# A change to a kernel

A Trainium2 kernel in Tile. Each change is traced through the code before it is run; then its result is given, and at the end why.

## The inputs

From the reference program:

~~~python
D_MODEL = 1024
BATCH = 1
SEQ = 2048
DEPTH = 1
CTX_LEN = 256
GRID_W = 64
EXPAND = 2
D_MIX = EXPAND * D_MODEL
D_S5 = D_MIX // 2
D_LRU = D_MIX - D_S5
S5_GROUP = 16
S5_GROUPS = D_S5 // S5_GROUP
S5_STATE = 64
LRU_HEADS = 16
LRU_HEAD_DIM = D_LRU // LRU_HEADS
LRU_C = 8.0
CONV_W = 4
CONV_PAD = (1, 2)
N_DIR = 2
EPS = 1e-6
kernel_name = "hybrid_s5_rglru_prefix_block"
~~~

The reference program's inputs, by name, type and shape:

~~~text
x: float32 [1, 2048, 1024]
c: float32 [1, 1024]
ctx: float32 [1, 256, 1024]
c_ctx: float32 [1024]
w_mod: float32 [1, 1024, 3072]
b_mod: float32 [1, 3072]
norm_g: float32 [1, 1024]
w_in: float32 [1, 1024, 4096]
s5_a_re: float32 [1, 2, 64, 64]
s5_a_im: float32 [1, 2, 64, 64]
s5_log_step: float32 [1, 2, 64]
s5_b_re: float32 [1, 2, 64, 64, 16]
s5_b_im: float32 [1, 2, 64, 64, 16]
s5_c_re: float32 [1, 2, 64, 16, 64]
s5_c_im: float32 [1, 2, 64, 16, 64]
s5_d: float32 [1, 1024]
s5_w_glu: float32 [1, 1024, 1024]
s5_b_glu: float32 [1, 1024]
lru_conv_w: float32 [1, 4, 1024]
lru_conv_b: float32 [1, 1024]
lru_w_a: float32 [1, 2, 16, 64, 64]
lru_b_a: float32 [1, 2, 1024]
lru_w_x: float32 [1, 2, 16, 64, 64]
lru_b_x: float32 [1, 2, 1024]
lru_lam: float32 [1, 2, 1024]
w_out: float32 [1, 2048, 1024]
final_g: float32 [1024]
~~~

## The kernel

This version passes the check below. Parts that the changes do not touch are left out, as marked.

~~~python
import math
from contextlib import ExitStack
from itertools import chain, islice
import concourse.bass as bass
import concourse.tile as tile
from concourse import mybir
from concourse.masks import make_identity
F32 = mybir.dt.float32
F32R = mybir.dt.float32r
AF = mybir.ActivationFunctionType
ALU = mybir.AluOpType
PSUM = bass.MemoryType.PSUM
DRAM = bass.MemoryType.DRAM
P = 128
D = 1024
KT = 8
L = 2048
LC = 256
ROWS = 32
EPS = 1e-6
G = 64
NCH = 144
T = 16
TWO_PI = 2.0 * math.pi
def merge(main, *sides):
    acc = [0.0] * len(sides)
    for _ in main:
        for i, (gen, rate) in enumerate(sides):
            acc[i] += rate
            while acc[i] >= 1.0:
                acc[i] -= 1.0
                next(gen, None)
RT = {}
def drain(gen):
    if gen is not None:
        for _ in gen:
            pass
class Block:
    def __init__(self, tc, ios):
        self.tc, self.nc = tc, tc.nc
        self.io = ios
    def constants(self, cp):
        nc, io = self.nc, self.io
        self.ident = cp.tile([P, P], F32, name="ident")
        make_identity(nc, self.ident)
        self.eps = cp.tile([P, 1], F32, name="eps")
        nc.vector.memset(self.eps, EPS)
        self.col = {}
    def columns(self, cp, tmp, rows, eng, silu=False):
        nc = self.nc
        n = sum(k for _, k in rows)
        st = tmp.tile([P, P], F32, tag="vst", bufs=2, name="vst")
# ... lines 53 to 58 left out
        ps = self.psT.tile([P, 512], F32, tag="t", name="psv")
        nc.tensor.transpose(ps[:, :n], st[:n, :], self.ident[:n, :n])
        ct = cp.tile([P, n], F32, name=f"vcol{n}")
        nc.vector.tensor_copy(out=ct, in_=ps[:, :n])
        off = 0
        for name, k in rows:
            self.col[name] = ct[:, off:off + k]
            off += k
    def vectors(self, cp, tmp):
        self.columns(cp, tmp, [("norm_g", 8), ("b_mod", 24), ("lru_conv_w", 32), ("lru_conv_b", 8), ("lru_b_a", 16),
                               ("lru_b_x", 16), ("lru_lam", 16), ("s5_b_glu", 8)], self.nc.gpsimd)
    def flat(self, name):
        ap = self.io[name]
        nd = len(ap.shape)
        if nd == 1:
            return ap
        names = " ".join("abcdef"[:nd])
        return ap.rearrange(f"{names} -> ({names})")
    def lam_consts(self, cp, tmp):
        nc, v = self.nc, self.nc.vector
        lam = self.col["lru_lam"]
        t = lambda n: tmp.tile([P, 16], F32, name=n)
        ab, z, s, s2, acc, mx = (t(n) for n in ("lab", "lz", "ls", "ls2", "lacc", "lmx"))
# ... lines 82 to 95 left out
        self.c8h = cp.tile([P, 16], F32, name="c8h")
        self.nc8 = cp.tile([P, 16], F32, name="nc8")
        v.tensor_scalar(out=self.c8h, in0=acc, scalar1=4.0, scalar2=None, op0=ALU.mult)
        v.tensor_scalar(out=self.nc8, in0=acc, scalar1=-8.0, scalar2=None, op0=ALU.mult)
    def adaln(self, cp, tmp):
        nc, v = self.nc, self.nc.vector
        wm = self.io["w_mod"].rearrange("o (k p) n -> p (o k) n", p=P)
        sc = self.cond = cp.tile([P, KT, 2], F32, name="cond")
        v.tensor_copy(out=sc[:, :, 0], in_=self.col["c"])
        v.tensor_copy(out=sc[:, :, 1], in_=self.col["c_ctx"])
        ps2 = self.psG.tile([P, 512], F32, tag="g", name="psm2")
        pm = ps2[:, :32].rearrange("p (j s) -> p j s", s=2)
        prev = None
        for ch in range(9):
            row = None
            if ch < 8:
                w = tmp.tile([P, KT, 256], F32, tag="wmod", bufs=3, name="wmod")
                nc.sync.dma_start(out=w, in_=wm[:, :, ch * 256:(ch + 1) * 256])
                ps = self.psM.tile([P, 512], F32, tag="mm", name="psm")
                for k in range(KT):
                    nc.tensor.matmul(ps[0:2, :256], lhsT=sc[:, k, :], rhs=w[:, k, :], start=(k == 0), stop=(k == KT - 1))
                row = tmp.tile([2, 256], F32, tag="modrow", bufs=2, name="modrow")
# ... lines 118 to 123 left out
        self.ga = cp.tile([P, 2, KT], F32, name="ga")
        self.sh = cp.tile([P, 2, KT], F32, name="sh")
        bm = self.col["b_mod"]
        for s in range(2):
            v.tensor_add(out=self.sh[:, s, :], in0=pm[:, 0:8, s], in1=bm[:, 0:8])
            v.tensor_add(out=self.ga[:, s, :], in0=pm[:, 8:16, s], in1=bm[:, 8:16])
            v.scalar_tensor_tensor(out=self.ga[:, s, :], in0=self.ga[:, s, :], scalar=1.0,
                                   in1=self.col["norm_g"], op0=ALU.add, op1=ALU.mult)
    def gate_row(self, pool, tmp):
        nc, v = self.nc, self.nc.vector
        wm = self.io["w_mod"].rearrange("o (k p) n -> p (o k) n", p=P)
        self.gt = pool.tile([P, D], F32, name="gt")
        ones = tmp.tile([1, P], F32, name="ones")
        row = tmp.tile([1, D], F32, name="gtrow")
        v.memset(ones, 1.0)
        nc.sync.dma_start(out=row, in_=self.io["b_mod"][0:1, 2 * D:3 * D])
        for n in range(8):
            w = self.wp.tile([P, KT, P], F32, tag="wraw", bufs=2, name="wgt")
            nc.sync.dma_start(out=w, in_=wm[:, :, 2 * D + n * P:2 * D + (n + 1) * P])
            ps = self.psT.tile([P, 512], F32, tag="t", name="psg")
            for k in range(KT):
                nc.tensor.matmul(ps[0:1, :P], lhsT=self.cond[:, k, 0:1], rhs=w[:, k, :],
                                 start=(k == 0), stop=(k == KT - 1))
            yield
            sl = slice(n * P, (n + 1) * P)
            v.tensor_add(out=row[:, sl], in0=ps[0:1, :P], in1=row[:, sl])
        for n in range(2):
            sl = slice(n * 512, (n + 1) * 512)
            ps = self.psT.tile([P, 512], F32, tag="t", name="psg2")
            nc.tensor.matmul(ps, lhsT=ones, rhs=row[:, sl], start=True, stop=True)
            nc.scalar.copy(out=self.gt[:, sl], in_=ps)
            yield
    def xhat(self, tmp, new, srcs, s, act):
        nc, v = self.nc, self.nc.vector
        n = len(srcs)
        xs = []
        rs = tmp.tile([P, 4], F32, tag="rs", bufs=3, name="rs")
        for i, src in enumerate(srcs):
            x = tmp.tile([P, D], F32, tag="xrow", bufs=6 if not act else 4, name="xrow")
            src(x)
            sq = tmp.tile([P, D], mybir.dt.bfloat16, tag="xf", bufs=2, name="sq")
            nc.scalar.activation(out=sq, in_=x, func=AF.Square, accum_out=rs[:, i:i + 1])
            xs.append(x)
        nc.scalar.activation(out=rs[:, :n], in_=rs[:, :n], func=AF.Sqrt, scale=1.0 / D, bias=self.eps)
        v.reciprocal(out=rs[:, :n], in_=rs[:, :n])
        for i, x in enumerate(xs):
            if act:
                nc.scalar.activation(out=x, in_=x, func=AF.Copy, scale=rs[:, i:i + 1])
            else:
                v.tensor_scalar(out=x, in0=x, scalar1=rs[:, i:i + 1], scalar2=None, op0=ALU.mult)
        yield
        w = n * P
        hi, lo = new()
        for k in range(KT):
            ps = self.psT.tile([P, 512], F32, tag="t", name="pst")
            for i in range(n):
                nc.tensor.transpose(ps[:, i * P:(i + 1) * P], xs[i][:, k * P:(k + 1) * P], self.ident)
            xf = tmp.tile([P, 512], F32, tag="xf", bufs=2, name="xf")
            nc.scalar.activation(out=xf[:, :w], in_=ps[:, :w], func=AF.Identity, bias=self.sh[:, s, k:k + 1],
                                 scale=self.ga[:, s, k:k + 1])
            if act:
                nc.scalar.copy(out=hi[:, k, :w], in_=xf[:, :w])
            else:
                v.tensor_copy(out=hi[:, k, :w], in_=xf[:, :w])
            v.tensor_sub(out=lo[:, k, :w], in0=xf[:, :w], in1=hi[:, k, :w])
            if k % 4 == 3:
                yield
    def xrows(self, q, i):
        def load(t):
            xv = self.io["x"].rearrange("o (r c) d -> c (o r) d", c=64)
            self.nc.sync.dma_start(out=t, in_=xv[16 * q + 4 * i:16 * q + 4 * i + 4])
        return load
    def ctxrows(self, i):
        def load(t):
            self.nc.sync.dma_start(out=t, in_=self.io["ctx"][0, i * P:(i + 1) * P, :])
        return load
    def wblock(self, pool, src, copy):
        nc = self.nc
        lo = pool.tile([P, KT, P], F32R, tag="wlo", bufs=2, name="wlo")
        hi = pool.tile([P, KT, P], F32R, tag="whi", bufs=2, name="whi")
        raw = pool.tile([P, KT, P], F32, tag="wraw", bufs=2, name="wraw")
        nc.sync.dma_start(out=raw, in_=src)
        copy(out=hi, in_=raw)
        nc.vector.tensor_sub(out=lo, in0=raw, in1=hi)
        return hi, lo
    def mm3(self, ps, whi, wlo, xhi, xlo, kt=KT):
        nc = self.nc
        for k in range(kt):
            nc.tensor.matmul(ps, lhsT=whi(k), rhs=xhi(k), start=(k == 0), stop=False)
            nc.tensor.matmul(ps, lhsT=whi(k), rhs=xlo(k), start=False, stop=False)
            nc.tensor.matmul(ps, lhsT=wlo(k), rhs=xhi(k), start=False, stop=(k == kt - 1))
    def projections(self, half, kinds):
        nc = self.nc
        win = self.io["w_in"].rearrange("o (k p) n -> p (o k) n", p=P)
        base = {"u_s5": 0, "g_s5": D, "u_lru": 2 * D, "g_lru": 3 * D}
        def weights(kind, b):
            cs = base[kind] + b * P
            return self.wblock(self.wp, win[:, :, cs:cs + P], nc.vector.tensor_copy if half else nc.scalar.copy)
        blocks = [(kind, b) for group in kinds for b in range(8) for kind in group]
        w = weights(*blocks[0])
        for i, (kind, b) in enumerate(blocks):
            whi, wlo = w
            tiles = [2 * half, 2 * half + 1]
            if half == 0 and kind[0] == "u":
                tiles = ["c"] + tiles
            r = slice(b * P, (b + 1) * P)
            if kind == "u_s5":
                off = 16 if half == 0 else 0
                st = self.stp.tile([P, T, 64 + off], F32, tag="st4", bufs=2, name="zst")
            elif kind == "g_s5":
                st = self.stp.tile([P, T, 64], F32, tag="st4", bufs=2, name="gst")
            for tl in tiles:
                n = 256 if tl == "c" else 512
                xh, xl = self.xh[tl]
                ps = self.psM.tile([P, 512], F32, tag="mm", name="pp")
                self.mm3(ps[:, :n], lambda k: whi[:, k, :], lambda k: wlo[:, k, :],
                         lambda k: xh[:, k, :n], lambda k: xl[:, k, :n])
                if kind in ("u_lru", "g_lru"):
                    o = self.stp.tile([P, 512], F32, tag="st2", bufs=3, name="ust")
                    if kind == "u_lru":
                        nc.scalar.copy(out=o[:, :n], in_=ps[:, :n])
                        pos = 0 if tl == "c" else LC + tl * 512
                        nc.scalar.dma_start(out=self.U[r, pos:pos + n], in_=o[:, :n])
                    else:
                        nc.scalar.activation(out=o, in_=ps, func=AF.Silu)
                        nc.scalar.dma_start(out=self.GL[r, tl * 512:tl * 512 + 512], in_=o)
                elif kind == "u_s5":
                    if tl == "c":
                        nc.scalar.copy(out=st[:, ::-1, 0:16], in_=ps[:, :256].rearrange("p (c j) -> p j c", j=T))
                    else:
                        o = off + (tl % 2) * 32
                        nc.scalar.copy(out=st[:, ::-1, o:o + 32], in_=ps.rearrange("p (j r) -> p j r", j=T))
                else:
                    o = (tl % 2) * 32
                    nc.scalar.activation(out=st[:, :, o:o + 32], in_=ps.rearrange("p (j r) -> p j r", j=T),
                                         func=AF.Silu)
                if tl == tiles[0] and i + 1 < len(blocks):
                    w = weights(*blocks[i + 1])
                yield
            if kind == "u_s5":
                cs = slice(80, NCH) if half else slice(0, 80)
                for kt in range(2):
                    nc.sync.dma_start(out=self.ZU[kt, r, :, cs], in_=st[:, kt * 8:kt * 8 + 8, :])
            elif kind == "g_s5":
                nc.scalar.dma_start(out=self.GS[half][r], in_=st)
    def lru_weights(self, lp, b):
        nc = self.nc
        gw = lp.tile([P, 2, 2, P], F32, tag="gw", bufs=2, name="gw")
        nc.gpsimd.memset(gw[0:64, :, :, 64:128], 0.0)
        nc.gpsimd.memset(gw[64:128, :, :, 0:64], 0.0)
        for w, name in enumerate(("lru_w_a", "lru_w_x")):
            for e in range(2):
                src = self.io[name][0, :, 2 * b + e].rearrange("d i j -> i d j")
                nc.sync.dma_start(out=gw[e * 64:(e + 1) * 64, :, w, e * 64:(e + 1) * 64], in_=src)
        return gw
    def lru(self, lp):
        nc, v = self.nc, self.nc.vector
        X0 = LC + 3
        N = X0 + L
        tl_x = [(X0 + i * 512, 512) for i in range(4)]
        cw, cb = self.col["lru_conv_w"], self.col["lru_conv_b"]
        c_, x_ = slice(0, LC), slice(X0, N)
        rows = lambda b: slice(b * P, (b + 1) * P)
        def load(b):
            gw = self.lru_weights(lp, b)
            ut = lp.tile([P, N + 3], F32, tag="ut", bufs=1, name="ut")
            nc.gpsimd.memset(ut[:, 0:1], 0.0)
            nc.gpsimd.memset(ut[:, LC + 1:LC + 4], 0.0)
            nc.gpsimd.memset(ut[:, N + 1:N + 3], 0.0)
            nc.sync.dma_start(out=ut[:, 1:1 + LC], in_=self.U[rows(b), 0:LC])
            nc.sync.dma_start(out=ut[:, X0 + 1:X0 + 1 + L], in_=self.U[rows(b), LC:])
            return gw, ut
        def conv(b, ut):
            xc = lp.tile([P, N], F32, tag="xc", bufs=1, name="xc")
            nc.scalar.activation(out=xc, in_=ut[:, 1:1 + N], func=AF.Identity, bias=cb[:, b:b + 1],
                                 scale=cw[:, 8 + b:9 + b])
            for k in (0, 2, 3):
                v.scalar_tensor_tensor(out=xc, in0=ut[:, k:k + N], scalar=cw[:, k * 8 + b:k * 8 + b + 1],
                                       in1=xc, op0=ALU.mult, op1=ALU.add)
            return xc
        def gates(b, d, gw, xc):
            rr = lp.tile([P, N], F32, tag="rr", bufs=2, name="rr")
            gi = lp.tile([P, N], F32, tag="gi", bufs=3, name="gi")
            bias = [self.col[n][:, d * 8 + b:d * 8 + b + 1] for n in ("lru_b_a", "lru_b_x")]
            for o, n in [(0, X0)] + (tl_x if d == 0 else tl_x[::-1]):
                for w, dst in ((0, rr), (1, gi)):
                    ps = self.psG.tile([P, 512], F32, tag="g", name="pg")
                    nc.tensor.matmul(ps[:, :n], lhsT=gw[:, d, w, :], rhs=xc[:, o:o + n], start=True, stop=True)
                    nc.scalar.activation(out=dst[:, o:o + n], in_=ps[:, :n], func=AF.Sigmoid, bias=bias[w])
                yield rr, gi
        def decay(b, d, rr):
            aa = lp.tile([P, N], F32, tag="aa", bufs=2, name="aa")
            dc = slice(d * 8 + b, d * 8 + b + 1)
            nc.scalar.activation(out=aa, in_=rr, func=AF.Exp, scale=self.nc8[:, dc])
            nc.scalar.activation(out=rr, in_=rr, func=AF.Tanh, scale=self.c8h[:, dc])
            return aa
        def root(rr):
            nc.scalar.activation(out=rr, in_=rr, func=AF.Sqrt)
        def inject(rr, gi, aa):
            v.scalar_tensor_tensor(out=rr, in0=aa, scalar=1.0, in1=rr, op0=ALU.add, op1=ALU.mult)
            v.tensor_mul(out=gi, in0=gi, in1=rr)
        def scan(d, gi, aa):
            f = (lambda t, s: t[:, s]) if d == 0 else (lambda t, s: t[:, s][:, ::-1])
            init = gi[:, LC - 1:LC] if d == 0 else gi[:, 0:1]
            v.tensor_tensor_scan(out=f(gi, c_), data0=f(aa, c_), data1=f(gi, c_), initial=0.0,
                                 op0=ALU.mult, op1=ALU.add)
            v.tensor_tensor_scan(out=f(gi, x_), data0=f(aa, x_), data1=f(gi, x_), initial=init,
                                 op0=ALU.mult, op1=ALU.add)
        gw, ut = load(0)
        xc = conv(0, ut)
        yield from range(10)
        for b in range(8):
            if b < 7:
                gw2, ut = load(b + 1)
            for rf, gf in gates(b, 0, gw, xc):
                yield
            af = decay(b, 0, rf)
            v.tensor_mul(out=gf, in0=gf, in1=xc)
            yield from range(5)
            root(rf)
            yield from range(3)
            for i, (rb, gb) in enumerate(gates(b, 1, gw, xc)):
                yield
                if i == 1:
                    inject(rf, gf, af)
                if i == 4:
                    scan(0, gf, af)
            ab = decay(b, 1, rb)
            v.tensor_mul(out=gb, in0=gb, in1=xc)
            yield from range(5)
            if b < 7:
                gw, xc = gw2, conv(b + 1, ut)
            root(rb)
            yield from range(7)
            inject(rb, gb, ab)
            scan(1, gb, ab)
            v.tensor_add(out=gb[:, x_], in0=gb[:, x_], in1=gf[:, x_])
            yo = lp.tile([P, T, 4, ROWS], F32, tag="rr", bufs=2, name="yo")
            for q in range(4):
                g = lp.tile([P, 512], F32, tag="gl", bufs=2, name="gl")
                nc.sync.dma_start(out=g, in_=self.GL[rows(b), q * 512:(q + 1) * 512])
                v.tensor_mul(out=yo[:, :, q, :],
                             in0=gb[:, X0 + q * 512:X0 + (q + 1) * 512].rearrange("p (j r) -> p j r", j=T),
                             in1=g.rearrange("p (j r) -> p j r", j=T))
            nc.gpsimd.dma_start(out=self.YL[rows(b), :], in_=yo.rearrange("p j q r -> p (j q r)"))
            yield
    def s5_params(self, sp, tmp):
        nc, v = self.nc, self.nc.vector
        S, B3 = [P, G], [P, G, T]
        tt = lambda n: tmp.tile(S, F32, tag="prm_" + n, bufs=1, name="prm_" + n)
        raw = {}
        for nm in ("s5_a_re", "s5_a_im"):
            st = tmp.tile([G, 2, 64], F32, tag="prm_st", bufs=2, name="prm_st")
            nc.sync.dma_start(out=st, in_=self.io[nm][0].rearrange("d g n -> g d n"))
            ps = self.psT.tile([P, 512], F32, tag="t", name="psp")
# ... lines 379 to 392 left out
        MAGIC = 12582912.0
# ... lines 394 to 407 left out
        self.PR = sp.tile([P, G, T], F32, name="PR")
        self.PI = sp.tile([P, G, T], F32, name="PI")
        QR = tmp.tile([P, T + 1, G], F32, name="QR")
        QI = tmp.tile([P, T + 1, G], F32, name="QI")
# ... lines 412 to 415 left out
        ta = tmp.tile([P, 8, G], F32, name="ta")
# ... lines 417 to 431 left out
        self.A16 = self.cp.tile([P, 2, 2, G], F32, name="A16")
# ... lines 433 to 437 left out
        cR, cI, a1R, a1I = (sp.tile(S, F32, name=n) for n in ("cR", "cI", "a1R", "a1I"))
# ... lines 439 to 456 left out
        self.CE = sp.tile([P, 3] + B3[1:], F32, name="CE")
        self.WE = sp.tile([P, G, 3, T], F32, name="WE")
        bR, bI = self.WE[:, :, 0], self.WE[:, :, 1]
        for nm, t in (("s5_b_re", bR), ("s5_b_im", bI)):
            for d in range(2):
                nc.sync.dma_start(out=t[d * 64:(d + 1) * 64], in_=self.io[nm][0, d].rearrange("g n h -> n g h"))
        for nm, q, sign in (("s5_c_re", 0, 1.0), ("s5_c_im", 1, -1.0)):
            tv = self.CE[:, q].rearrange("p (a b) h -> p a (b h)", b=8)
            for half in range(2):
                st = self.stp.tile([P, 512], F32, tag="st2", bufs=3, name="cst").rearrange(
                    "p (a d n) -> p a d n", a=4, d=2)
                for d in range(2):
                    src = self.io[nm][0, d, half * 32:(half + 1) * 32].rearrange("(a b) h n -> (b h) a n", b=8)
                    nc.sync.dma_start(out=st[:, :, d, :], in_=src)
                ps = self.psG.tile([P, 512], F32, tag="g", name="psc")
                for a in range(4):
# ... lines 473 to 476 left out
        self.BR, self.BI = sp.tile(B3, F32, name="BR"), sp.tile(B3, F32, name="BI")
        def cmul(oR, oI, sR, sI, xR, xI, t):
            sR, sI = (s.unsqueeze(2).to_broadcast(B3) for s in (sR, sI))
            v.tensor_mul(out=oR, in0=xR, in1=sR)
            v.tensor_mul(out=t, in0=xI, in1=sI)
            v.tensor_sub(out=oR, in0=oR, in1=t)
            v.tensor_mul(out=oI, in0=xI, in1=sR)
            v.tensor_mul(out=t, in0=xR, in1=sI)
            v.tensor_add(out=oI, in0=oI, in1=t)
# ... lines 486 to 490 left out
    def s5_tables(self, tp):
        nc, v = self.nc, self.nc.vector
        bb = [tp.tile([P, 2, 2, 2, T], F32, name=f"bblk{i}") for i in range(3)]
        for t in bb:
            v.memset(t, 0.0)
        def product(o, sh, pR, pI, x, xsw):
            t = tp.tile(sh, F32, tag="ot", bufs=1, name="ot")
            v.tensor_mul(out=o, in0=pR, in1=x)
            v.tensor_mul(out=t, in0=pI, in1=xsw)
            v.tensor_add(out=o, in0=o, in1=t)
        def outputs(gq):
            E = tp.tile([P, 2, 4, T, T], F32, tag="E", bufs=2, name="E")
            gs = slice(4 * gq, 4 * gq + 4)
            sh = [P, 4, T, T]
            pR, pI = (p[:, gs, :].unsqueeze(3).to_broadcast(sh) for p in (self.PR, self.PI))
            for c in range(2):
                x, xsw = (self.CE[:, i, gs, :].unsqueeze(2).to_broadcast(sh) for i in (c, c + 1))
                product(E[:, c], sh, pR, pI, x, xsw)
            nc.gpsimd.dma_start(out=self.ED[gq], in_=E.rearrange("p c g i h -> p (c g i h)"))
            return E
        def inputs(gp, W, kt):
            gs = slice(2 * gp, 2 * gp + 2)
            sh = [P, 2, 2 * T, 8]
            pR, pI = (p[:, gs, kt * 8:kt * 8 + 8].unsqueeze(2).to_broadcast(sh) for p in (self.PR, self.PI))
            x, xsw = (self.WE[:, gs, i:i + 2, :].rearrange("p g c h -> p g (c h)").unsqueeze(3).to_broadcast(sh)
                      for i in (1, 0))
            product(W[:, kt].rearrange("p g c h j -> p g (c h) j"), sh, pR, pI, x, xsw)
        def transposed(gp, W):
            Wt = tp.tile([P, 2, 2, 2, P], F32, tag="Wt", bufs=2, name="Wt")
            for g in range(2):
                ps = self.psT.tile([P, 512], F32, tag="t", name="psw")
# ... lines 522 to 530 left out
        def masked(gp):
            gs = slice(2 * gp, 2 * gp + 2)
            blk = bb[gp % 3]
            for c, src in ((0, self.BR), (1, self.BI)):
                for d in range(2):
                    nc.scalar.copy(out=blk[d * 64:(d + 1) * 64, c, :, d, :], in_=src[d * 64:(d + 1) * 64, gs, :])
            return blk
        def lags(E, blk):
            ps = self.psG.tile([P, 512], F32, tag="g", name="psk")
            pk = ps[:, :128].rearrange("p (a g d h) -> p a g d h", a=2, g=2, d=2)
            for a in range(2):
                for g in range(2):
                    for c in range(2):
                        nc.tensor.matmul(pk[:, a, g], lhsT=E[:, c, g, a * 8:a * 8 + 8, :].rearrange("p i h -> p (i h)"),
                                         rhs=blk[:, c, g], start=(c == 0), stop=(c == 1))
            return pk
        def keep(gp, pk, kt_sb):
            q = (gp % 2) * 2
            for a in range(2):
                v.tensor_copy(out=kt_sb[:, a, :, q:q + 2, :], in_=pk[:, a].rearrange("p g d h -> p d g h"))
        def rows(kt_sb):
            ps = self.psG.tile([P, 512], F32, tag="g", name="psk2")
            for a in range(2):
                nc.tensor.transpose(ps[:, a * P:(a + 1) * P], kt_sb[:, a].rearrange("p d g h -> p (d g h)"), self.ident)
            z = ps[0:64, 256:272]
            lag0 = lambda a, d: kt_sb[:, a, d].rearrange("p g h -> p (g h)")
            nc.tensor.matmul(z, lhsT=lag0(0, 0), rhs=self.ident[:, 0:16], start=True, stop=False)
            nc.tensor.matmul(z, lhsT=lag0(1, 1), rhs=self.ident[:, 112:128], start=False, stop=True)
            kk = self.stp.tile([P, 512], F32, tag="st2", bufs=3, name="kk")[:, :256]
            nc.scalar.copy(out=kk, in_=ps[:, :256])
            return z, kk
        def store(g0, z, kk):
            k0 = tp.tile([64, T], F32, tag="k0", bufs=2, name="k0")
            v.scalar_tensor_tensor(out=k0, in0=self.dmask, scalar=self.d64[:, g0 // 4:g0 // 4 + 1], in1=z,
                                   op0=ALU.mult, op1=ALU.add)
            kd = self.KD[g0:g0 + 4]
            nc.gpsimd.dma_start(out=kd[:, :, 0:15, :].rearrange("g h l k -> (g h) (l k)"), in_=kk[64:128, 0:240])
            nc.gpsimd.dma_start(out=kd[:, :, 16:31, :].rearrange("g h l k -> (g h) (l k)"), in_=kk[0:64, 16:256])
            nc.gpsimd.dma_start(out=kd[:, :, 15, :].rearrange("g h k -> (g h) k"), in_=k0)
        kt_sb = last = quad = None
        made = {}
        for gp in range(G // 2 + 3):
# ... lines 573 to 583 left out
            if gp < G // 2:
# ... lines 585 to 587 left out
                E = E4[:, :, gp % 2 * 2:gp % 2 * 2 + 2]
            yield
            if pg >= 0 and pg < G // 2:
                if pg % 2 == 0:
                    kt_sb = tp.tile([P, 2, 2, 4, T], F32, tag="kts", bufs=2, name="kts")
# ... lines 593 to 595 left out
            if gp < G // 2:
                W = tp.tile([P, 2, 2, 2, T, 8], F32, tag="W", bufs=3, name="W")
# ... lines 598 to 603 left out
    def s5_skip(self, cp, tmp):
        nc, v = self.nc, self.nc.vector
        st = tmp.tile([16, 64], F32, name="dst")
        nc.sync.dma_start(out=st, in_=self.flat("s5_d").rearrange("(a b) -> a b", b=64))
        ps = self.psT.tile([P, 512], F32, tag="t", name="psd")
        nc.tensor.transpose(ps[:64, :16], st, self.ident[:16, :16])
        self.d64 = cp.tile([64, 16], F32, name="d64")
        v.tensor_copy(out=self.d64, in_=ps[:64, :16])
        self.dmask = cp.tile([64, T], F32, name="dmask")
        v.tensor_reduce(out=self.dmask, in_=self.ident[0:64, 0:64].rearrange("p (g h) -> p h g", h=T),
                        axis=mybir.AxisListType.X, op=ALU.add)
    def s5_inputs(self, gp, zt, hb):
        nc = self.nc
        for gl in range(32):
            g = hb * 32 + gl
            gi = gl % 2
            if gi == 0:
                u = self.load_u(gp, g)
                w = gp.tile([P, 2, 2, 2, P], F32, tag="t2", bufs=2, name="wt")
                nc.sync.dma_start(out=w.rearrange("p g k c m -> p g (k c m)"),
                                  in_=self.WD[g:g + 2].rearrange("g p a -> p g a"))
            ps = self.psM.tile([P, 512], F32, tag="mm", name="pw")
            pw = ps[:, :2 * NCH].rearrange("p (c n) -> p c n", c=2)
            for c in range(2):
                for kt in range(2):
                    nc.tensor.matmul(pw[:, c, :], lhsT=w[:, gi, kt, c, :], rhs=u[:, kt, gi, :],
                                     start=(kt == 0), stop=(kt == 1))
            z = zt[:, :, gl, :]
            nc.scalar.copy(out=z[0:64, :, 1:17], in_=pw[0:64, :, 0:16])
            nc.scalar.copy(out=z[64:128, :, 1:17][:, :, ::-1], in_=pw[64:128, :, 0:16])
            src = pw[:, :, 16:].rearrange("p c (q r) -> p c q r", q=4)
            nc.scalar.copy(out=z[0:64, :, 17:145].rearrange("p c (r q) -> p c q r", q=4), in_=src[0:64])
            nc.scalar.copy(out=z[64:128, :, 17:145][:, :, ::-1].rearrange("p c (r q) -> p c q r", q=4),
                           in_=src[64:128])
            yield
    def load_u(self, gp, g):
        nc = self.nc
        u = gp.tile([P, 2, 2, NCH], F32, tag="u", bufs=3, name="u")
        for kt in range(2):
            src = self.ZU[kt, g * 16:(g + 2) * 16].rearrange("(g h) j c -> (h j) g c", g=2)
            nc.sync.dma_start(out=u[:, kt], in_=src)
        return u
    def s5_scan(self, sp, zt, hb):
# ... lines 647 to 650 left out
        for s in range(NCH):
            cur, nxt = zt[:, :, :, s], zt[:, :, :, s + 1]
            p1 = sp.tile([P, 2, 32], F32, tag=f"p1{hb}", bufs=2, name="p1")
            p2 = sp.tile([P, 2, 32], F32, tag=f"p2{hb}", bufs=2, name="p2")
# ... lines 655 to 659 left out
    def s5_outputs(self, gp, zt, hb):
        nc = self.nc
        for gl in range(32):
            g = hb * 32 + gl
            gi = gl % 2
            if gi == 0:
                u = self.load_u(gp, g)
                e = gp.tile([P, 2, 2, T, T], F32, tag="t2", bufs=2, name="et")
                src = self.ED[g // 4].rearrange("p (c a) -> p c a", c=2)[:, :, g % 4 * 256:g % 4 * 256 + 512]
                nc.sync.dma_start(out=e.rearrange("p c g j h -> p c (g j h)"), in_=src)
                ps = self.psM.tile([P, 512], F32, tag="mm", name="py")
                py = ps.rearrange("p (g a n) -> p g a n", g=2, a=2)
            m = gp.tile([P, 2, T, T], F32, tag="mt", bufs=3, name="mt")
# ... lines 673 to 676 left out
            h = gp.tile([P, 2, P], F32, tag="h", bufs=2, name="h")
# ... lines 678 to 688 left out
            if gi == 1:
                y = gp.tile([P, 4, P], F32, tag="y", bufs=2, name="y")
# ... lines 691 to 694 left out
    def wfull(self, pool, rp, src, tag, out, gate=False):
        nc = self.nc
        hi = pool.tile([P, KT, D], F32R, tag=tag + "hi", bufs=1, name=tag + "hi")
        lo = pool.tile([P, KT, D], F32R, tag=tag + "lo", bufs=1, name=tag + "lo")
        out += [hi, lo]
        for k in range(KT):
            raw = rp.tile([P, D], F32, tag="wfraw", bufs=1, name="wfraw")
            nc.sync.dma_start(out=raw, in_=src[k * P:(k + 1) * P, :])
            if gate:
                nc.vector.tensor_mul(out=raw, in0=raw, in1=self.gt)
            nc.scalar.copy(out=hi[:, k, :], in_=raw)
            nc.vector.tensor_sub(out=lo[:, k, :], in0=raw, in1=hi[:, k, :])
            yield
    def tok_rows(self, ap, j):
        return ap.rearrange("(r q j) d -> j q r d", q=4, j=T)[j]
    def out_lru(self, op, wl):
        nc, v = self.nc, self.nc.vector
        whi, wlo = wl
        x = self.io["x"].rearrange("o t d -> (o t) d")
        for j in range(T):
            hi, lo = self.split_rows(op, "yl", self.YL.rearrange("(b p) t -> p b t", p=P)[:, :, j * P:(j + 1) * P], P)
            ht = op.tile([P, D], F32, tag="hres", bufs=2, name="hres")
            nc.sync.dma_start(out=ht, in_=self.tok_rows(x, j))
            self.out_tile(op, hi, lo, whi, wlo, ht)
            nc.gpsimd.dma_start(out=self.HP[j], in_=ht)
            yield
    def split_rows(self, op, tag, src, n):
        nc = self.nc
        raw = op.tile([P, KT, n], F32, tag=tag + "r", bufs=1, name=tag + "r")
        hi = op.tile([P, KT, n], F32R, tag=tag + "h", bufs=2, name=tag + "h")
        lo = op.tile([P, KT, n], F32R, tag=tag + "l", bufs=2, name=tag + "l")
        nc.sync.dma_start(out=raw, in_=src)
        nc.scalar.copy(out=hi, in_=raw)
        nc.vector.tensor_sub(out=lo, in0=raw, in1=hi)
        return hi, lo
    def out_tile(self, op, hi, lo, whi, wlo, ht):
        v = self.nc.vector
        for n in range(2):
            cs = slice(n * 512, (n + 1) * 512)
            ps = self.psM.tile([P, 512], F32, tag="mm", name="po")
            self.mm3(ps, lambda k: hi[:, k, :], lambda k: lo[:, k, :],
                     lambda k: whi[:, k, cs], lambda k: wlo[:, k, cs])
            v.tensor_add(out=ht[:, cs], in0=ps, in1=ht[:, cs])
    def glu(self, op, wg):
# ... lines 739 to 741 left out
        ZD = self.ZD.rearrange("(b p) j c -> p b (j c)", p=P)
        N = 256
        def load(jp):
            y = op.tile([P, KT, N], F32, tag="y3", bufs=3, name="y3")
            for b in range(8):
                for j in range(2):
                    nc.sync.dma_start(out=y[:, b, j * P:(j + 1) * P], in_=self.YT[b * 8:(b + 1) * 8, jp * 2 + j])
            return y
        nxt = self.split(op, load(0))
        for jp in range(8):
            y, yh, yl = nxt
            gs = op.tile([P, 2, KT, 2, 64], F32, tag="gs", bufs=1, name="gs")
# ... lines 754 to 756 left out
            for b in range(8):
                ps = self.psM.tile([P, 512], F32, tag="mm", name="pgl")
# ... lines 759 to 763 left out
                sg = op.tile([P, N], F32, tag="sg", bufs=2, name="sg")
# ... lines 765 to 773 left out
    def split(self, op, y):
        yh = op.tile([P, KT, 256], F32R, tag="yh", bufs=2, name="yh")
        yl = op.tile([P, KT, 256], F32R, tag="yl", bufs=2, name="yl")
        for h in range(2):
            hs = slice(h * 4, h * 4 + 4)
            self.nc.scalar.copy(out=yh[:, hs], in_=y[:, hs])
            self.nc.vector.tensor_sub(out=yl[:, hs], in0=y[:, hs], in1=yh[:, hs])
        return y, yh, yl
    def tail(self, op, hp, ws):
        nc, v = self.nc, self.nc.vector
        whi, wlo = ws
        fg = hp.tile([P, D], F32, name="fg")
        nc.sync.dma_start(out=fg, in_=self.flat("final_g").unsqueeze(0).to_broadcast([P, D]))
        out = self.io["out"].rearrange("o t d -> (o t) d")
        ZD = self.ZD.rearrange("(b p) j c -> p b (j c)", p=P)
        def load(jp):
            y = op.tile([P, KT, 256], F32, tag="y3", bufs=3, name="y3")
            nc.sync.dma_start(out=y, in_=ZD[:, :, jp * 256:(jp + 1) * 256])
            return y
        def rows(j):
            ht = hp.tile([P, D], F32, tag="ht", bufs=4, name="ht")
            nc.sync.dma_start(out=ht, in_=self.HP[j])
            return ht
# ... lines 797 to 799 left out
        for jp in range(8):
            _, yh, yl = nxt
            for i in range(2):
# ... lines 803 to 812 left out
                ot = hp.tile([P, D], F32, tag="ot", bufs=2, name="ot")
                ss = hp.tile([P, 1], F32, tag="fss", bufs=2, name="fss")
# ... lines 815 to 820 left out
    def build(self):
        tc, nc = self.tc, self.nc
        with ExitStack() as es:
            pool = lambda st, name, side="left", **k: st.enter_context(
                tc.tile_pool(name=name, bufs=k.pop("bufs", 1), **({} if "space" in k else {"side": side}), **k))
            dp = pool(es, "dram", space=DRAM)
            dt = lambda n, s: dp.tile(s, F32, name=n)
# ... lines 828 to 843 left out
            with ExitStack() as eP, ExitStack() as eL:
# ... lines 845 to 847 left out
                def new(pl, q):
                    def make():
                        n = LC if q == "c" else 512
                        self.xh[q] = tuple(pl().tile([P, KT, n], F32R, name=f"x{q}{i}") for i in "hl")
                        return self.xh[q]
                    return make
                xrows = lambda q: [self.xrows(q, i) for i in range(4)]
                with ExitStack() as eA, ExitStack() as eS:
# ... lines 856 to 883 left out
                    def prepare():
                        self.spb = pool(eS, "spb", "right")
                        yield from par
                        with ExitStack() as eT:
                            yield from self.s5_tables(pool(eT, "tp", "right"))
                        eS.close()
                        xb = pool(eP, "xb", "right")
                        with ExitStack() as eT:
                            tx = pool(eT, "tx2", "right")
                            for q in (2, 3):
                                yield from self.xhat(tx, new(lambda: xb, q), xrows(q), 0, True)
                    side = prepare()
                    merge(self.projections(0, (("u_lru",), ("u_s5",), ("g_lru",), ("g_s5",))), [side, RT.get("A", 1.0)])
                    drain(side)
                fp = pool(es, "fp")
                proj = self.projections(1, (("u_lru", "g_lru"), ("u_s5",), ("g_s5",)))
                with ExitStack() as eL:
                    lp = pool(eL, "lp")
                    lru = self.lru(lp)
                    gate = self.gate_row(fp, lp)
                    merge(islice(proj, RT.get("B0", 10)), [gate, 1.0])
                    drain(gate)
                    merge(islice(proj, RT.get("B1", 44)), [lru, RT.get("LR", 6.5)])
                    drain(lru)
                with ExitStack() as e3:
                    gp = pool(e3, "gp")
                    zts = []
                    def states(h):
                        zts.append(pool(e3, f"zp{h}").tile([P, 2, 32, NCH + 1], F32, name=f"z{h}"))
                        return self.s5_inputs(gp, zts[h], h)
                    sin = states(0)
                    merge(proj, [sin, RT.get("I0", 2.5)])
                    eP.close()
                    drain(sin)
                    sin = states(1)
                    scans = [self.s5_scan(gp, zts[h], h) for h in range(2)]
                    outs = [self.s5_outputs(gp, zts[h], h) for h in range(2)]
                    wg = []
                    with ExitStack() as eO:
                        wlp = pool(eO, "wlp", "right")
                        wl = []
                        load = self.wfull(wlp, wlp, self.io["w_out"][0, D:2 * D, :], "wl", wl, True)
                        merge(sin, [load, 0.4], [scans[0], RT.get("S0", 1.5)])
                        drain(load)
                        op = pool(eO, "op", "right")
                        side = self.out_lru(op, wl)
                        merge(scans[0], [side, RT.get("O1", 0.08)])
                        merge(scans[1], [outs[0], RT.get("Z0", 0.25)], [side, RT.get("O2", 0.02)])
                        drain(outs[0])
                        merge(islice(outs[1], 18), [side, RT.get("O3", 0.4)])
                        drain(side)
                    wgp = pool(eW, "wgp", "right")
                    load = self.wfull(wgp, pool(e3, "wgr"), self.io["s5_w_glu"][0], "wg", wg)
                    merge(outs[1], [load, 0.7])
                    drain(load)
            with eW, ExitStack() as e4:
                ws = []
# ... lines 941 to 945 left out
_INS = ["x", "c", "ctx", "c_ctx", "w_mod", "b_mod", "norm_g", "w_in", "s5_a_re", "s5_a_im", "s5_log_step",
        "s5_b_re", "s5_b_im", "s5_c_re", "s5_c_im", "s5_d", "s5_w_glu", "s5_b_glu", "lru_conv_w", "lru_conv_b",
        "lru_w_a", "lru_b_a", "lru_w_x", "lru_b_x", "lru_lam", "w_out", "final_g"]
_OUTS = [((1, 2048, 1024), "float32")]
def kernel(**inputs):
# ... lines 951 to 957 left out
    for name in _INS:
        a = _np.ascontiguousarray(inputs[name])
        arrays[f"in_{name}_dram"] = a
        ios[name] = nc.dram_tensor(f"in_{name}_dram", a.shape, _mybir.dt.from_np(a.dtype), kind="ExternalInput").ap()
    shape, dtype = _OUTS[0]
    ios["out"] = nc.dram_tensor("out_0_dram", shape, _mybir.dt.from_np(_np.dtype(dtype)), kind="ExternalOutput").ap()
# ... lines 964 to 968 left out
~~~

## The check

Each version is built for the chip and then run in the instruction-level simulator with its race detector on. The run must end, and the outputs must be finite and agree with the reference within bounds. A version can fail by a data race, a semaphore race, a deadlock, NaN or inf, wrong values, a read of memory that it has not written, or a refusal by the build. The simulator fills memory that was never written with NaN and refuses most reads of bytes that still belong to an earlier tile. Tile gives a tile its slot at its first write; tiles of one tag take their slots in the order in which the code first writes them, while other ready work may be reordered; a deadlock over slots is found when the kernel is built.

## Change 1, to the kernel above

~~~diff
--- before.py
+++ after.py
@@ -30,7 +30,6 @@
             while acc[i] >= 1.0:
                 acc[i] -= 1.0
                 next(gen, None)
-RT = {}
 def drain(gen):
     if gen is not None:
         for _ in gen:
@@ -134,7 +133,7 @@
         wm = self.io["w_mod"].rearrange("o (k p) n -> p (o k) n", p=P)
         self.gt = pool.tile([P, D], F32, name="gt")
         ones = tmp.tile([1, P], F32, name="ones")
-        row = tmp.tile([1, D], F32, name="gtrow")
+        row = self.stp.tile([P, T, 80], F32, tag="st4", bufs=2, name="gtrow").rearrange("p a b -> p (a b)")[0:1, :D]
         v.memset(ones, 1.0)
         nc.sync.dma_start(out=row, in_=self.io["b_mod"][0:1, 2 * D:3 * D])
         for n in range(8):
@@ -239,13 +238,17 @@
                 self.mm3(ps[:, :n], lambda k: whi[:, k, :], lambda k: wlo[:, k, :],
                          lambda k: xh[:, k, :n], lambda k: xl[:, k, :n])
                 if kind in ("u_lru", "g_lru"):
-                    o = self.stp.tile([P, 512], F32, tag="st2", bufs=3, name="ust")
+                    o = self.stp.tile([P, 512], F32, tag="st2", bufs=2, name="ust")
                     if kind == "u_lru":
                         nc.scalar.copy(out=o[:, :n], in_=ps[:, :n])
                         pos = 0 if tl == "c" else LC + tl * 512
                         nc.scalar.dma_start(out=self.U[r, pos:pos + n], in_=o[:, :n])
                     else:
-                        nc.scalar.activation(out=o, in_=ps, func=AF.Silu)
+                        if half:
+                            nc.scalar.activation(out=o, in_=ps, func=AF.Sigmoid)
+                            nc.vector.tensor_mul(out=o, in0=ps, in1=o)
+                        else:
+                            nc.scalar.activation(out=o, in_=ps, func=AF.Silu)
                         nc.scalar.dma_start(out=self.GL[r, tl * 512:tl * 512 + 512], in_=o)
                 elif kind == "u_s5":
                     if tl == "c":
@@ -284,6 +287,7 @@
         cw, cb = self.col["lru_conv_w"], self.col["lru_conv_b"]
         c_, x_ = slice(0, LC), slice(X0, N)
         rows = lambda b: slice(b * P, (b + 1) * P)
+        big = lambda tag, n: lp.tile([P, N], F32, tag=tag, bufs=n, name=tag)
         def load(b):
             gw = self.lru_weights(lp, b)
             ut = lp.tile([P, N + 3], F32, tag="ut", bufs=1, name="ut")
@@ -294,78 +298,78 @@
             nc.sync.dma_start(out=ut[:, X0 + 1:X0 + 1 + L], in_=self.U[rows(b), LC:])
             return gw, ut
         def conv(b, ut):
-            xc = lp.tile([P, N], F32, tag="xc", bufs=1, name="xc")
+            xc = big("xc", 1)
             nc.scalar.activation(out=xc, in_=ut[:, 1:1 + N], func=AF.Identity, bias=cb[:, b:b + 1],
                                  scale=cw[:, 8 + b:9 + b])
             for k in (0, 2, 3):
                 v.scalar_tensor_tensor(out=xc, in0=ut[:, k:k + N], scalar=cw[:, k * 8 + b:k * 8 + b + 1],
                                        in1=xc, op0=ALU.mult, op1=ALU.add)
             return xc
-        def gates(b, d, gw, xc):
-            rr = lp.tile([P, N], F32, tag="rr", bufs=2, name="rr")
-            gi = lp.tile([P, N], F32, tag="gi", bufs=3, name="gi")
+        def gates(b, d, gw, xc, rr, gi):
             bias = [self.col[n][:, d * 8 + b:d * 8 + b + 1] for n in ("lru_b_a", "lru_b_x")]
             for o, n in [(0, X0)] + (tl_x if d == 0 else tl_x[::-1]):
                 for w, dst in ((0, rr), (1, gi)):
-                    ps = self.psG.tile([P, 512], F32, tag="g", name="pg")
+                    pool, tag = ((self.psG, "g"), (self.psT, "t"))[w]
+                    ps = pool.tile([P, 512], F32, tag=tag, name="pg")
                     nc.tensor.matmul(ps[:, :n], lhsT=gw[:, d, w, :], rhs=xc[:, o:o + n], start=True, stop=True)
                     nc.scalar.activation(out=dst[:, o:o + n], in_=ps[:, :n], func=AF.Sigmoid, bias=bias[w])
-                yield rr, gi
-        def decay(b, d, rr):
-            aa = lp.tile([P, N], F32, tag="aa", bufs=2, name="aa")
-            dc = slice(d * 8 + b, d * 8 + b + 1)
-            nc.scalar.activation(out=aa, in_=rr, func=AF.Exp, scale=self.nc8[:, dc])
-            nc.scalar.activation(out=rr, in_=rr, func=AF.Tanh, scale=self.c8h[:, dc])
-            return aa
-        def root(rr):
-            nc.scalar.activation(out=rr, in_=rr, func=AF.Sqrt)
-        def inject(rr, gi, aa):
-            v.scalar_tensor_tensor(out=rr, in0=aa, scalar=1.0, in1=rr, op0=ALU.add, op1=ALU.mult)
-            v.tensor_mul(out=gi, in0=gi, in1=rr)
-        def scan(d, gi, aa):
-            f = (lambda t, s: t[:, s]) if d == 0 else (lambda t, s: t[:, s][:, ::-1])
-            init = gi[:, LC - 1:LC] if d == 0 else gi[:, 0:1]
-            v.tensor_tensor_scan(out=f(gi, c_), data0=f(aa, c_), data1=f(gi, c_), initial=0.0,
-                                 op0=ALU.mult, op1=ALU.add)
-            v.tensor_tensor_scan(out=f(gi, x_), data0=f(aa, x_), data1=f(gi, x_), initial=init,
-                                 op0=ALU.mult, op1=ALU.add)
+                yield
+        def finish(b, aa, gi, tt):
+            for d in range(2):
+                v.scalar_tensor_tensor(out=tt[d], in0=aa[d], scalar=1.0, in1=tt[d], op0=ALU.add, op1=ALU.mult)
+                v.tensor_mul(out=gi[d], in0=gi[d], in1=tt[d])
+                yield
+                f = (lambda t, s: t[:, s]) if d == 0 else (lambda t, s: t[:, s][:, ::-1])
+                init = tt[d][:, LC - 1:LC] if d == 0 else tt[d][:, 0:1]
+                v.tensor_tensor_scan(out=f(tt[d], c_), data0=f(aa[d], c_), data1=f(gi[d], c_), initial=0.0,
+                                     op0=ALU.mult, op1=ALU.add)
+                v.tensor_tensor_scan(out=f(tt[d], x_), data0=f(aa[d], x_), data1=f(gi[d], x_), initial=init,
+                                     op0=ALU.mult, op1=ALU.add)
+                yield
+            v.tensor_add(out=tt[1][:, x_], in0=tt[1][:, x_], in1=tt[0][:, x_])
+            yo = big("rr", 3)[:, :L].rearrange("p (j q r) -> p j q r", j=T, q=4)
+            for q in range(4):
+                g = lp.tile([P, 512], F32, tag="gl", bufs=1, name="gl")
+                nc.sync.dma_start(out=g, in_=self.GL[rows(b), q * 512:(q + 1) * 512])
+                v.tensor_mul(out=yo[:, :, q, :],
+                             in0=tt[1][:, X0 + q * 512:X0 + (q + 1) * 512].rearrange("p (j r) -> p j r", j=T),
+                             in1=g.rearrange("p (j r) -> p j r", j=T))
+            nc.gpsimd.dma_start(out=self.YL[rows(b), :], in_=yo.rearrange("p j q r -> p (j q r)"))
+            yield
         gw, ut = load(0)
         xc = conv(0, ut)
-        yield from range(10)
+        yield
+        prev = iter(())
         for b in range(8):
             if b < 7:
                 gw2, ut = load(b + 1)
-            for rf, gf in gates(b, 0, gw, xc):
-                yield
-            af = decay(b, 0, rf)
-            v.tensor_mul(out=gf, in0=gf, in1=xc)
-            yield from range(5)
-            root(rf)
-            yield from range(3)
-            for i, (rb, gb) in enumerate(gates(b, 1, gw, xc)):
-                yield
-                if i == 1:
-                    inject(rf, gf, af)
-                if i == 4:
-                    scan(0, gf, af)
-            ab = decay(b, 1, rb)
-            v.tensor_mul(out=gb, in0=gb, in1=xc)
-            yield from range(5)
+            rr, gi, tt = [], [], []
+            for d in range(2):
+                rr.append(big("rr", 3))
+                gi.append(big("gi", 3))
+                for i, _ in enumerate(gates(b, d, gw, xc, rr[d], gi[d])):
+                    if i % 2 == 0:
+                        next(prev, None)
+                    yield
+            drain(prev)
+            for d in range(2):
+                tt.append(big("tt", 2))
+                nc.scalar.activation(out=tt[d], in_=rr[d], func=AF.Tanh, scale=self.c8h[:, d * 8 + b:d * 8 + b + 1])
+            for d in range(2):
+                v.tensor_mul(out=gi[d], in0=gi[d], in1=xc)
+            yield
+            for d in range(2):
+                nc.scalar.activation(out=rr[d], in_=rr[d], func=AF.Exp, scale=self.nc8[:, d * 8 + b:d * 8 + b + 1])
+            yield
             if b < 7:
                 gw, xc = gw2, conv(b + 1, ut)
-            root(rb)
-            yield from range(7)
-            inject(rb, gb, ab)
-            scan(1, gb, ab)
-            v.tensor_add(out=gb[:, x_], in0=gb[:, x_], in1=gf[:, x_])
-            yo = lp.tile([P, T, 4, ROWS], F32, tag="rr", bufs=2, name="yo")
-            for q in range(4):
-                g = lp.tile([P, 512], F32, tag="gl", bufs=2, name="gl")
-                nc.sync.dma_start(out=g, in_=self.GL[rows(b), q * 512:(q + 1) * 512])
-                v.tensor_mul(out=yo[:, :, q, :],
-                             in0=gb[:, X0 + q * 512:X0 + (q + 1) * 512].rearrange("p (j r) -> p j r", j=T),
-                             in1=g.rearrange("p (j r) -> p j r", j=T))
-            nc.gpsimd.dma_start(out=self.YL[rows(b), :], in_=yo.rearrange("p j q r -> p (j q r)"))
+            yield
+            for d in range(2):
+                nc.scalar.activation(out=tt[d], in_=tt[d], func=AF.Sqrt)
+            yield
+            yield
+            prev = finish(b, rr, gi, tt)
+        for _ in prev:
             yield
     def s5_params(self, sp, tmp):
         nc, v = self.nc, self.nc.vector
@@ -463,7 +467,7 @@
         for nm, q, sign in (("s5_c_re", 0, 1.0), ("s5_c_im", 1, -1.0)):
             tv = self.CE[:, q].rearrange("p (a b) h -> p a (b h)", b=8)
             for half in range(2):
-                st = self.stp.tile([P, 512], F32, tag="st2", bufs=3, name="cst").rearrange(
+                st = self.stp.tile([P, 512], F32, tag="st2", bufs=2, name="cst").rearrange(
                     "p (a d n) -> p a d n", a=4, d=2)
                 for d in range(2):
                     src = self.io[nm][0, d, half * 32:(half + 1) * 32].rearrange("(a b) h n -> (b h) a n", b=8)
@@ -556,7 +560,7 @@
             lag0 = lambda a, d: kt_sb[:, a, d].rearrange("p g h -> p (g h)")
             nc.tensor.matmul(z, lhsT=lag0(0, 0), rhs=self.ident[:, 0:16], start=True, stop=False)
             nc.tensor.matmul(z, lhsT=lag0(1, 1), rhs=self.ident[:, 112:128], start=False, stop=True)
-            kk = self.stp.tile([P, 512], F32, tag="st2", bufs=3, name="kk")[:, :256]
+            kk = self.stp.tile([P, 512], F32, tag="st2", bufs=2, name="kk")[:, :256]
             nc.scalar.copy(out=kk, in_=ps[:, :256])
             return z, kk
         def store(g0, z, kk):
@@ -893,7 +897,7 @@
                             for q in (2, 3):
                                 yield from self.xhat(tx, new(lambda: xb, q), xrows(q), 0, True)
                     side = prepare()
-                    merge(self.projections(0, (("u_lru",), ("u_s5",), ("g_lru",), ("g_s5",))), [side, RT.get("A", 1.0)])
+                    merge(self.projections(0, (("u_lru",), ("u_s5",), ("g_lru",), ("g_s5",))), [side, 1.0])
                     drain(side)
                 fp = pool(es, "fp")
                 proj = self.projections(1, (("u_lru", "g_lru"), ("u_s5",), ("g_s5",)))
@@ -901,9 +905,9 @@
                     lp = pool(eL, "lp")
                     lru = self.lru(lp)
                     gate = self.gate_row(fp, lp)
-                    merge(islice(proj, RT.get("B0", 10)), [gate, 1.0])
+                    merge(islice(proj, 6), [gate, 1.0])
                     drain(gate)
-                    merge(islice(proj, RT.get("B1", 44)), [lru, RT.get("LR", 6.5)])
+                    merge(islice(proj, 46), [lru, 3.6])
                     drain(lru)
                 with ExitStack() as e3:
                     gp = pool(e3, "gp")
@@ -912,7 +916,7 @@
                         zts.append(pool(e3, f"zp{h}").tile([P, 2, 32, NCH + 1], F32, name=f"z{h}"))
                         return self.s5_inputs(gp, zts[h], h)
                     sin = states(0)
-                    merge(proj, [sin, RT.get("I0", 2.5)])
+                    merge(proj, [sin, 2.5])
                     eP.close()
                     drain(sin)
                     sin = states(1)
@@ -923,14 +927,14 @@
                         wlp = pool(eO, "wlp", "right")
                         wl = []
                         load = self.wfull(wlp, wlp, self.io["w_out"][0, D:2 * D, :], "wl", wl, True)
-                        merge(sin, [load, 0.4], [scans[0], RT.get("S0", 1.5)])
+                        merge(sin, [load, 0.4], [scans[0], 1.5])
                         drain(load)
                         op = pool(eO, "op", "right")
                         side = self.out_lru(op, wl)
-                        merge(scans[0], [side, RT.get("O1", 0.08)])
-                        merge(scans[1], [outs[0], RT.get("Z0", 0.25)], [side, RT.get("O2", 0.02)])
+                        merge(scans[0], [side, 0.08])
+                        merge(scans[1], [outs[0], 0.25], [side, 0.02])
                         drain(outs[0])
-                        merge(islice(outs[1], 18), [side, RT.get("O3", 0.4)])
+                        merge(islice(outs[1], 18), [side, 0.4])
                         drain(side)
                     wgp = pool(eW, "wgp", "right")
                     load = self.wfull(wgp, pool(e3, "wgr"), self.io["s5_w_glu"][0], "wg", wg)
~~~

### Trace

1. The hunks in order.
   - `RT = {}` is removed, and its printed uses become constants.
   - `gate_row` takes `row` from `self.stp`, tag `st4`, as `[0:1, :D]` of a flattened [P,16,80] tile.
   - Tag `st2` goes from 3 to 2 slots (`ust`, `cst`, `kk`).
   - `g_lru` in half 1 becomes Sigmoid plus `tensor_mul(out=o, in0=ps, in1=o)`.
   - `lru` is rewritten: `big`, tags `rr` 3, `gi` 3, `tt` 2, `xc` 1, `gl` 1; `aa` is gone. Gate PSUM tiles alternate between `psG` and `psT`. `finish` runs one block late.
   - `build`: 6 and 46 main steps replace 10 and 44, and the `lru` rate is 3.6 where it was 6.5.

2. Names. Does anything still read `RT`? Every printed `RT.get` is replaced. Parts of `build` are left out, so no finding rests on them. The constants equal the old defaults except for 6, 46 and 3.6.

3. Producer of U. Half 1 visits u0, g0, u1, g1, ... with two yields each. Block u_k is stored by main yield 4k+2, and g_k by 4k+4. After 6 yields u0, g0 and u1 are in. `lru` call 1 runs `load(0)` and `conv(0)`. Iteration b then has 5+5 gate yields plus 5 more, 15 in all, so `load(b+1)` runs in call 2+15b.
   - b=0: call 2, main step ceil(2/3.6)=1, total 7; u1 needs 6.
   - b=1: call 17, step 5, total 11; u2 needs 10.
   - b=3: call 47, step 14, total 20; u4 needs 18.
   - b=6: call 92, step 26, total 32; u7 needs 30.
   The general margin is ceil((2+15b)/3.6) ≥ 4b, which holds. Every load is traced after its writes, so Tile orders it.

4. GL. `finish(b)` reads GL on its fifth `next`. The nexts of iteration b+1 fall at i=0,2,4 of each direction, so the fifth is call 24+15b. For b=0 that is step 7, total 13, against 4 needed. For b=6, call 114, step 32, total 38, against 28. Block 7 runs at the end, after all 32 yields. The columns of half 0 were written earlier.

5. Tag `rr`, three slots. First writes come as rr(0,0), rr(0,1), rr(1,0), rr(1,1), yo(0), rr(2,0), rr(2,1), yo(1). Can one wait on a release that only later code makes?
   - rr(1,1) needs rr(0,0). Its last reader is the d=0 scan, traced at the second `next` (d=0, i=2), before the d=1 gates.
   - yo(0) needs rr(0,1). Its last reader is the d=1 scan at the fourth `next`; yo is at the fifth.
   - rr(2,0) needs a slot: those live are rr(1,0), rr(1,1) and yo(0), and the YL store of yo(0) is already traced.
   - The last trip, yo(7), comes after both scans of block 7.
   No cycle appears.

6. Tag `gi`, three slots and two tiles a block. gi(1,0) takes the third. gi(1,1) is first written by the d=1 gates, after the d=0 scan of `finish(0)`, the last reader of gi(0,0). gi(2,0) takes the slot of gi(0,1), whose last reader is the fourth `next`. This holds only because the scan now writes `tt`, so `gi` is dead after it.

7. Tag `tt`, two slots. `drain(prev)` precedes both first writes, so the sum and the yo products of the earlier block are traced first. `xc` has one slot: `conv(b+1)` follows both gate passes and both `gi` by `xc` multiplies. `ut` has one: `load(b+1)` follows `conv(b)`. `gw` has two slots, current and next. `gl` has one: each load waits for the product before it, which is traced ahead of it.

8. Values. Tanh reads `rr` before Exp overwrites it in place, so `rr` ends as a and `tt` as tanh. Sqrt then (a+1)·tt matches the old chain. The scan writes `tt`, and `init` reads `tt[0][:, 255]` or `tt[1][:, 0]`, both written by the context scan just before; Tile orders that same-engine read. The Trainium skill warns that the DRAIN alone does not make it safe, and Tile supplies the wait. Are the columns 256..258 defined? `(0, X0)` covers 259 columns of both gates, and `conv` fills all N of `xc`, so they are. The yo view takes 2048 of 2307 columns with j=16, q=4, r=32, the old layout.

9. Late binding: `finish(b, rr, gi, tt)` binds its arguments when called, and the next iteration makes fresh lists. `iter(())` accepts `next(prev, None)` and `drain`.

10. `gtrow`. 16·80=1280 elements, and the first 1024 of partition 0 are used. The DMA fills all 1024 before the adds. Does `st4` starve? The six main steps touch u_lru and g_lru only, and `drain(gate)` finishes before u_s5 at yield 33. The operand starts at partition 0, as `ones` does for the K=1 matmul.

11. Tag `st2`, two slots. In the `lru` phase one `ust` is copied and stored before the next. In `s5_tables` `kk` may be held while `ust` turns over the other slot. The loop that holds `quad` is partly left out; one name holds one `kk`. `cst` has no yield inside its loop.

12. Sigmoid then product: one PSUM input and one SBUF input on VectorE, which the Trainium skill's PSUM page allows (at most one tensor input from PSUM). The result x·sigmoid(x) equals Silu. The `psT` gate tiles have the `[P, 512]` shape of that pool's others; no bank is added. The matmul, activation and product on one bank are chained by dependencies.

13. Space in bytes per partition during `lru`. `lp`: 9·9228=83052, `ut` 9240, `gl` 2048, `gw` 4096, `ones` 512, in total 98948 (about 99136 with 32-byte rounding). `fp` 4096. `wp` 24576. `stp` 10240+4096=14336. `xb` 4·16384=65536. Printed constants about 2592. The sum is about 210272, against about 212,800, so about 2,500 remain. The old total was 1036 lower before rounding (+9228 −2048 −4096 −2048). Pools in the left-out lines of `build` cannot be added; the printed ones fit.

14. After `lru`, 52 main yields are done. u_s5 ends at 48, and its last ZU store is traced on resuming toward 49, before `s5_inputs` reads ZU. Twelve g_s5 steps remain, giving 30 of the 32 `sin` calls; the rest drain. The 126 or so `lru` calls fit within 46·3.6=165.

15. Forecast. No fault was found. The riskiest new access is `load(b+1)` reading U with a margin of one or two main yields at the changed rate; it is closed by `merge(islice(proj, 46), [lru, 3.6])` after six steps. The slot rotation of `rr` is closed by `next(prev, None)` at even i. What is left is the narrow SBUF sum with unseen pools. The version is expected to pass.

Verdict before the run: it passes the check (chance of passing: 87 in 100).

### Result

The version passed the check.

## Why change 1 passed

A near version produced NaN or inf:

~~~text
NonfiniteError: U_57 has 131072 nan elements, 50%
~~~

From that version to this one:

~~~diff
--- before.py
+++ after.py
@@ -31,5 +31,4 @@
                 acc[i] -= 1.0
                 next(gen, None)
-RT = {}
 def drain(gen):
     if gen is not None:
@@ -899,5 +898,5 @@
                                 yield from self.xhat(tx, new(lambda: xb, q), xrows(q), 0, True)
                     side = prepare()
-                    merge(self.projections(0, (("u_lru",), ("u_s5",), ("g_lru",), ("g_s5",))), [side, RT.get("A", 1.0)])
+                    merge(self.projections(0, (("u_lru",), ("u_s5",), ("g_lru",), ("g_s5",))), [side, 1.0])
                     drain(side)
                 fp = pool(es, "fp")
@@ -907,7 +906,7 @@
                     lru = self.lru(lp)
                     gate = self.gate_row(fp, lp)
-                    merge(islice(proj, RT.get("B0", 10)), [gate, 1.0])
+                    merge(islice(proj, 6), [gate, 1.0])
                     drain(gate)
-                    merge(islice(proj, RT.get("B1", 44)), [lru, RT.get("LR", 6.5)])
+                    merge(islice(proj, 46), [lru, 3.6])
                     drain(lru)
                 with ExitStack() as e3:
@@ -918,5 +917,5 @@
                         return self.s5_inputs(gp, zts[h], h)
                     sin = states(0)
-                    merge(proj, [sin, RT.get("I0", 2.5)])
+                    merge(proj, [sin, 2.5])
                     eP.close()
                     drain(sin)
@@ -929,12 +928,12 @@
                         wl = []
                         load = self.wfull(wlp, wlp, self.io["w_out"][0, D:2 * D, :], "wl", wl, True)
-                        merge(sin, [load, 0.4], [scans[0], RT.get("S0", 1.5)])
+                        merge(sin, [load, 0.4], [scans[0], 1.5])
                         drain(load)
                         op = pool(eO, "op", "right")
                         side = self.out_lru(op, wl)
-                        merge(scans[0], [side, RT.get("O1", 0.08)])
-                        merge(scans[1], [outs[0], RT.get("Z0", 0.25)], [side, RT.get("O2", 0.02)])
+                        merge(scans[0], [side, 0.08])
+                        merge(scans[1], [outs[0], 0.25], [side, 0.02])
                         drain(outs[0])
-                        merge(islice(outs[1], 18), [side, RT.get("O3", 0.4)])
+                        merge(islice(outs[1], 18), [side, 0.4])
                         drain(side)
                     wgp = pool(eW, "wgp", "right")
~~~

The easiest place to break is `load(b + 1)`, which reads `self.U[rows(b), LC:]` while `projections(1, ...)` is still writing those rows. Tile orders a read only behind writes already traced, so the trace order set by `merge` decides. That rule comes from the code and the message.

`load(b + 1)` falls in `lru` call 2+15b, and block u_k is complete at main yield 4k+2. With `islice(proj, 6)` and `[lru, 3.6]`, the totals at b=0 to 6 are 7, 11, 15, 20, 24, 28, 32. The needs are 6, 10, 14, 18, 22, 26, 30.

The near version has the same `lru` with 10, 44 and 6.5. At b=3 it just meets the need, 18 of 18. At b=4, call 62 comes in step 10, total 20, but u5 needs 22. Neither half 1 tile of u5 has been traced, so 1024 of 2048 columns are unwritten. That is 128·1024 = 131072 elements, 50%, as the message says. The block number is likely, since the message names only `U_57`.

The older passing kernel carried the same 10 and 6.5. Its longer iteration protected it: 31 yields a block after `yield from range(10)` put the b=4 load at call 135, total 31.

The trace in hindsight. The forecast was right. Step 3 decided it: call 2+15b against main yield 4k+2, margins of one or two yields. The near version's NaN confirms that this count is the live risk. Step 13 rested on printed pools only, with left-out lines in `build`; the pass settles that the build found space. Step 11 left the `kk` loop partly unseen; the pass settles that the build found no slot deadlock with `st2` at two slots. Steps 5 to 7 on slot rotation are likewise borne out. The near version on a chip is not run.

To carry over. When a generator merged beside its producer gets fewer yields per block, recount for every block the main yield at which it first reads DRAM against the yield at which the producer's write is traced, because an unchanged rate can then run ahead.
